# A change to a kernel

A Trainium2 kernel in Tile. Each change is traced through the code before it is run; then its result is given, and at the end why.

## The inputs

From the reference program:

~~~python
D_MODEL = 2048
BATCH = 1
SEQ = 256
DEPTH = 1
GRID_W = 64
CTX_LEN = 256
N_MOD = 6
SSD_HEAD_DIM = 64
SSD_HEADS = 32
SSD_WIDTH = SSD_HEADS * SSD_HEAD_DIM
SSD_GROUPS = 4
SSD_HPG = SSD_HEADS // SSD_GROUPS
SSD_STATE = 128
SSD_BC = SSD_GROUPS * SSD_STATE
SSD_CHUNK = 128
CONV_W = 4
CONV_PAD_LEFT = 2
LRU_WIDTH = D_MODEL
LRU_HEADS = 16
LRU_HEAD_DIM = LRU_WIDTH // LRU_HEADS
LRU_C = 8.0
FFN_HIDDEN = ((8 * D_MODEL + 2) // 3 + 255) // 256 * 256
IN_SIZES = (SSD_WIDTH, SSD_WIDTH, SSD_BC, SSD_BC, 2 * SSD_HEADS, LRU_WIDTH, LRU_WIDTH)
IN_COLS = sum(IN_SIZES)
IN_SPLITS = tuple(int(s) for s in np.cumsum(IN_SIZES)[:-1])
EPS = 1e-6
kernel_name = "hybrid_ssd_rglru_prefix_dit_block"
_first_inputs = setup_inputs
_narrow_inputs = setup_inputs
~~~

The reference program's inputs, by name, type and shape:

~~~text
x: float32 [1, 256, 2048]
c: float32 [1, 2048]
ctx: float32 [1, 256, 2048]
c_ctx: float32 [2048]
w_ada: float32 [1, 2048, 12288]
b_ada: float32 [1, 12288]
norm_mix: float32 [1, 2048]
norm_ffn: float32 [1, 2048]
w_in: float32 [1, 2048, 9280]
ssd_conv_w: float32 [1, 4, 3072]
ssd_conv_b: float32 [1, 3072]
ssd_dt_bias: float32 [1, 2, 32]
ssd_a_log: float32 [1, 2, 32]
ssd_d: float32 [1, 32]
ssd_norm: float32 [1, 2048]
w_out_ssd: float32 [1, 2048, 2048]
lru_conv_w: float32 [1, 4, 2048]
lru_conv_b: float32 [1, 2048]
lru_w_a: float32 [1, 2, 16, 128, 128]
lru_b_a: float32 [1, 2, 2048]
lru_w_x: float32 [1, 2, 16, 128, 128]
lru_b_x: float32 [1, 2, 2048]
lru_lambda: float32 [1, 2, 2048]
w_out_lru: float32 [1, 2048, 2048]
w_gate: float32 [1, 2048, 4096]
b_gate: float32 [1, 4096]
w_o: float32 [1, 2048, 2048]
ffn_w13: float32 [1, 2048, 11264]
ffn_w2: float32 [1, 5632, 2048]
final_norm: float32 [2048]
~~~

## The kernel

This version passes the check below. Parts that the changes do not touch are left out, as marked.

~~~python
# ... lines 1 to 3 stand in the diff
from concourse import mybir
from concourse._compat import with_exitstack
F32 = mybir.dt.float32
F32R = mybir.dt.float32r
AF = mybir.ActivationFunctionType
ALU = mybir.AluOpType
PSUM = bass.MemoryType.PSUM
P = 128
D = 2048
KT = D // P
T = 256
NH = 32
NG = 4
GRID_W = 64
ROWS = T // GRID_W
FH = 5632
FT = FH // P
# ... lines 21 to 26 stand in the diff
    ("lba", 32), ("lbx", 32), ("lam", 32), ("bgate", 32), ("c", 16), ("cc", 16),
]
COL = {}
_n = 0
for _k, _w in _COLS:
    COL[_k] = _n
# ... lines 33 to 46 stand in the diff
    cp = ctx.enter_context(tc.tile_pool(name="cp", bufs=1))
    wp = ctx.enter_context(tc.tile_pool(name="wp", bufs=4))
    tp = ctx.enter_context(tc.tile_pool(name="tp", bufs=2))
    big = ctx.enter_context(tc.tile_pool(name="big", bufs=1))
    pp = ctx.enter_context(tc.tile_pool(name="pp", bufs=2, space=PSUM))
    V = cp.tile([P, NCOL], F32, name="V")
    nc.sync.dma_start(V, vec)
    K = cp.tile([P, 3 * P + 2], F32, name="K")
    nc.sync.dma_start(K, cst)
    ident, mU, mL, sel = K[:, 0:P], K[:, P:2 * P], K[:, 2 * P:3 * P], K[:, 3 * P:3 * P + 2]
    DV = cp.tile([64, 2], F32, name="DV")
# ... lines 58 to 63 stand in the diff
    def col(name, i=0, n=1):
        o = COL[name] + i
        return V[:, o:o + n]
    T1 = big.tile([P, KT, 2 * T], F32R, name="T1")
    T2 = big.tile([P, KT, 2 * T], F32R, name="T2")
    yD = tc.dram_tile([KT, P, T], F32, name="yD")
# ... lines 70 to 75 stand in the diff
        return ps_tile("mm", name, 3)
    def lru_ps(name):
        return ps_tile("lru", name, 2)
    def ssd_ps(name):
        return ps_tile("ssd", name, 3)
# ... lines 81 to 87 stand in the diff
        dve.tensor_tensor(b, a, a, ALU.mult)
        dve.tensor_scalar(c, b, 1.0 / 17, None, ALU.mult)
        for k in (15, 13, 11, 9, 7, 5, 3):
            dve.scalar_tensor_tensor(c, c, 1.0 / k, b, ALU.add, ALU.mult)
        dve.scalar_tensor_tensor(a, c, 1.0, a, ALU.add, ALU.mult)
        dve.tensor_scalar(b, x, 0.0, None, ALU.max)
        dve.scalar_tensor_tensor(dst, a, 2.0, b, ALU.mult, ALU.add)
    def prep(job):
        job.w = []
        for k0 in range(0, job.kts, KP):
            n = min(KP, job.kts - k0)
            raw = wp.tile([P, KP, P], F32, tag="raw", name="raw", bufs=4)
            nc.sync.dma_start(raw[:, :n, :job.m], job.src[:, k0:k0 + n, :])
            if job.m < P:
                dve.memset(raw[:, :n, job.m:], 0.0)
            h = wp.tile([P, KP, P], F32R, tag="wh", name="wh", bufs=4)
            l = wp.tile([P, KP, P], F32R, tag="wl", name="wl", bufs=4)
# ... lines 105 to 110 stand in the diff
        for k in range(job.kts):
            h, l = job.w[k // KP]
            wh, wl = h[:, k % KP, :], l[:, k % KP, :]
            s, e = k == 0, k == last
            if job.mode == "both":
                pe.matmul(ps, wh, T1[:, k, :], start=s, stop=False)
                pe.matmul(ps, wh, T2[:, k, :], start=False, stop=False)
                pe.matmul(ps, wl, T1[:, k, :], start=False, stop=e)
            elif job.mode == "lat":
                pe.matmul(ps[:, :T], wh, T1[:, k, :T], start=s, stop=False)
                pe.matmul(ps[:, :T], wh, T2[:, k, :T], start=False, stop=False)
                pe.matmul(ps[:, :T], wl, T1[:, k, :T], start=False, stop=e)
            else:
                a = job.act(k)
                pe.matmul(ps, wh, a, start=s, stop=False, skip_group_check=True)
# ... lines 126 to 139 stand in the diff
        dve.tensor_tensor(t, ps[:, :T], t, ALU.add)
        return t
    def split(dst, src):
        act.copy(dst[:, :T], src)
# ... lines 144 to 206 stand in the diff
            act.copy(pad[:, 1, 2:2 + T], ps[:, T:])
        else:
            act.copy(pad[:, :nseq, 2:2 + T], ps[:, :nseq * T].rearrange("p (s t) -> p s t", s=nseq))
# ... lines 210 to 218 stand in the diff
    def gate_job(n):
# ... lines 220 to 281 stand in the diff
        wt = sd["wt"] = dk.tile([P, 7, 64], F32, name="wt")
        dec = sd["dec"] = dk.tile([P, 64], F32, name="dec")
        with tc.tile_pool(name="dp", bufs=1) as dp:
            x, t0, t1, t2, dt = (dp.tile([64, 2 * T], F32, name=f"dt{i}") for i in range(5))
# ... lines 286 to 292 stand in the diff
            on = ones[:64]
            o2 = t0
            dve.memset(o2, 1.0)
            ac = dp.tile([64, T], F32, name="ac")
            ex = dp.tile([64, P + T], F32, name="ex")
            f, b = slice(0, 32), slice(32, 64)
            def scan(o, i, n, pr):
                dve.tensor_tensor_scan(o, o2[pr, :n], i, 0.0, ALU.mult, ALU.add)
# ... lines 301 to 304 left out
            dve.memset(ex, 0.0)
            scan(ex[f, 0:P - 1][:, ::-1], da[f, 1:P][:, ::-1], P - 1, f)
            scan(ex[b, 1:P], da[b, P:2 * P - 1], P - 1, b)
            scan(ex[f, P:P + T - 1][:, ::-1], da[f, T + 1:2 * T][:, ::-1], T - 1, f)
            scan(ex[b, P + 1:P + T], da[b, T:2 * T - 1], T - 1, b)
# ... lines 310 to 316 stand in the diff
            pt = ssd_ps("pt")
            for i, src in enumerate((dt[:, 0:P], dt[:, P:T], ac[:, 0:P], ac[:, P:T],
                                     ex[:, 0:P], ex[:, P:2 * P], ex[:, 2 * P:])):
                pe.transpose(pt[:, 64 * i:64 * i + 64], src, ident[:64, :64])
            act.copy(wt.rearrange("p a b -> p (a b)"), pt[:, :7 * 64])
            dg = dp.tile([64, 64], F32, name="dg")
            dve.tensor_scalar(dg[f], ident[f, :64], ac[f, P - 1:P], None, ALU.mult)
# ... lines 324 to 335 stand in the diff
        def f(ps):
            gp = sd["gp"]
            Cm = sd["C"] = gp.tile([P, T], F32, tag="C", name="Cm", bufs=2)
            conv(ps, Cm.unsqueeze(1), col("cw", 4 * (20 + g), 4), col("cb", 20 + g), 1)
            sd["XS"] = gp.tile([P, 4, 2 * T], F32, tag="XS", name="XS", bufs=2)
        return f
    def xs_evac(g, t):
        def f(ps):
# ... lines 344 to 429 stand in the diff
                    for e in range(2):
# ... lines 431 to 485 stand in the diff
            act.activation(acc, t, AF.Square)
        else:
            act.activation(q, t, AF.Square)
            dve.tensor_tensor(acc, acc, q, ALU.add)
    def total_rstd(acc, name):
# ... lines 491 to 549 stand in the diff
            t = halves(ps, "wo")
# ... lines 551 to 574 stand in the diff
    def ffn_jobs(n):
# ... lines 576 to 606 stand in the diff
        return np.asarray(inputs[n])
    def ktiles(w):
        k, n = w.shape
        return w.reshape(k // P, P, n // P, P).transpose(2, 1, 0, 3)
    def chan(v, *lead):
        v = np.asarray(v)
        return v.reshape(-1, P).T
    w_in = a("w_in")[0]
    z, xs, bc, dt, xr, yr = np.split(w_in, [2048, 4096, 5120, 5184, 7232], axis=1)
    w_ada = a("w_ada")[0]
    sh, sc = w_ada[:, :D], w_ada[:, D:2 * D]
    def ada(w):
# ... lines 619 to 634 left out
    x = a("x")[0].T.reshape(KT, P, T)
    cx = a("ctx")[0].T.reshape(KT, P, T)
    wa, wx = a("lru_w_a")[0], a("lru_w_x")[0]
    return [
        np.concatenate([x, cx], axis=2).transpose(1, 0, 2),
# ... lines 640 to 646 stand in the diff
        ktiles(a("ffn_w13")[0]), ktiles(a("ffn_w2")[0]),
    ]
def kernel(**inputs):
    import numpy as _np
    import concourse.bacc as _bacc
    import concourse.tile as _tile
    from concourse import mybir as _mybir
# ... lines 654 to 656 left out
    for i, a in enumerate(_layout(inputs)):
        a = _np.ascontiguousarray(a)
        arrays[f"in_{i}_dram"] = a
        args.append(nc.dram_tensor(f"in_{i}_dram", a.shape, _mybir.dt.from_np(a.dtype), kind="ExternalInput").ap())
    args.append(nc.dram_tensor("out_0_dram", (P, KT, T), F32, kind="ExternalOutput").ap())
# ... lines 662 to 666 left out
~~~

## The check

Each version is built for the chip and then run in the instruction-level simulator with its race detector on. The run must end, and the outputs must be finite and agree with the reference within bounds. A version can fail by a data race, a semaphore race, a deadlock, NaN or inf, wrong values, a read of memory that it has not written, or a refusal by the build. The simulator fills memory that was never written with NaN and refuses most reads of bytes that still belong to an earlier tile. Tile gives a tile its slot at its first write; tiles of one tag take their slots in the order in which the code first writes them, while other ready work may be reordered; a deadlock over slots is found when the kernel is built.

## Change 1, to the kernel above

~~~diff
--- before.py
+++ after.py
@@ -1,3 +1,4 @@
+from collections import deque
 from contextlib import ExitStack
 import concourse.bass as bass
 import concourse.tile as tile
@@ -21,6 +22,7 @@
 EPS = 1e-6
 LRU_C = 8.0
 KP = 8
+N0 = 7
 _COLS = [
     ("nmix", 16), ("nffn", 16), ("fnorm", 16), ("ssdn", 16), ("bada", 96),
     ("cw", 96), ("cb", 24), ("dsk", 16), ("lcw", 64), ("lcb", 16),
@@ -33,14 +35,15 @@
     _n += _w
 NCOL = _n
 class Job:
-    def __init__(self, src, kts, mode, act, evac, m=P):
+    def __init__(self, src, kts, mode, act, evac, m=P, pre=None):
         self.src, self.kts, self.mode, self.act, self.evac, self.m = src, kts, mode, act, evac, m
+        self.pre = pre
         self.w = None
 @with_exitstack
 def hybrid_block(
     ctx: ExitStack, tc: tile.TileContext,
     xT, crow, vec, dtv, cst, w_ada_m, w_ada_r,
-    w_xr, w_xs, w_bc, w_dt, w_yr, w_z, w_gate, lru_w, w_os, w_ol, w_o, w13, w2, out,
+    w_x0, w_xr, w_xs, w_bc, w_dt, w_yr, w_z, w_gate, lru_w, w_os, w_ol, w_o, w13, w2, out,
 ):
     nc = tc.nc
     act, dve, pe = nc.scalar, nc.vector, nc.tensor
@@ -58,6 +61,7 @@
     nc.sync.dma_start(DV, dtv)
     ones = cp.tile([P, P], F32, name="ones")
     dve.memset(ones, 1.0)
+    junk = cp.tile([P, 1], F32, name="junk")
     epsb = cp.tile([P, 2], F32, name="epsb")
     dve.memset(epsb[:, 0:1], EPS)
     dve.memset(epsb[:, 1:2], 1e-30)
@@ -70,6 +74,13 @@
     rD = tc.dram_tile([KT, P, T], F32, name="rD")
     gD = tc.dram_tile([2 * KT, P, T], F32, name="gD")
     acD = tc.dram_tile([2, 2, NH, P], F32, name="acD")
+    prev = [None]
+    def fn(dst, src, func, **kw):
+        i = act.activation(dst, src, func, **kw).ins
+        if prev[0] is not None:
+            tc.add_manual_dep(i, prev[0].name, mybir.DependencyInfo(
+                mybir.DependencyClass.NoSync, mybir.DependencyReason.DATA), reason="table order")
+        prev[0] = i
     def ps_tile(tag, name, bufs):
         return pp.tile([P, 2 * T], F32, tag=tag, name=name, bufs=bufs)
     def mm_ps(name):
@@ -81,7 +92,7 @@
     def log1p_exp(dst, x, tmp):
         a, b, c = tmp
         dve.scalar_tensor_tensor(a, x, -1.0, x, ALU.mult, ALU.min)
-        act.activation(a, a, AF.Exp)
+        fn(a, a, AF.Exp)
         dve.tensor_scalar(b, a, 2.0, None, ALU.add)
         dve.reciprocal(c, b)
         dve.tensor_tensor(a, a, c, ALU.mult)
@@ -105,6 +116,8 @@
             act.copy(h[:, :n], raw[:, :n])
             dve.tensor_sub(l[:, :n], raw[:, :n], h[:, :n].bitcast(F32))
             job.w.append((h, l))
+        if job.pre:
+            job.pre()
     def product(job):
         ps = mm_ps("ps")
         last = job.kts - 1
@@ -126,14 +139,25 @@
                 pe.matmul(ps[:, T:], wl, a[:, :T], start=False, stop=e, skip_group_check=True)
         job.w = None
         job.evac(ps)
-    def run(jobs, ahead=2):
-        for j in jobs[:ahead]:
-            if j.w is None:
-                prep(j)
+    bg = deque()
+    def run(jobs, ahead=2, after=(), ada=(), every=1):
+        line = list(jobs) + list(after)
+        ada = deque(ada)
         for i, j in enumerate(jobs):
-            if i + ahead < len(jobs) and jobs[i + ahead].w is None:
-                prep(jobs[i + ahead])
+            for a in line[i:i + ahead + 1]:
+                if a.w is None:
+                    prep(a)
             product(j)
+            if i % every == every - 1 and ada:
+                ada_rest(ada.popleft())
+            for _ in range(2 if len(bg) > 7 else 1):
+                if bg:
+                    bg.popleft()()
+        for n in ada:
+            ada_rest(n)
+    def flush():
+        while bg:
+            bg.popleft()()
     def halves(ps, name):
         t = tp.tile([P, T], F32, tag="hv", name=name, bufs=4)
         act.copy(t, ps[:, T:])
@@ -144,63 +168,99 @@
         dve.tensor_sub(dst[:, T:], src, dst[:, :T].bitcast(F32))
     def rstd_of(ps, n, name):
         r = tp.tile([P, n], F32, tag="rstd", name=name, bufs=1)
-        act.activation(r, ps[:, :n], AF.Sqrt, bias=epsb[:, 0:1], scale=1.0 / D)
+        fn(r, ps[:, :n], AF.Sqrt, bias=epsb[:, 0:1], scale=1.0 / D)
         dve.reciprocal(r, r)
         return r
     MA = cp.tile([P, 4, KT], F32, name="MA")
-    SL = cp.tile([P, 32], F32, name="SL")
+    SL = cp.tile([P, 3, 32], F32, name="SL")
     with tc.tile_pool(name="st", bufs=1) as sp:
         X = sp.tile([P, KT, 2 * T], F32, name="X")
         for q in range(4):
             nc.sync.dma_start(X[:, 4 * q:4 * q + 4, :], xT[:, 4 * q:4 * q + 4, :])
         C = sp.tile([P, KT, 32], F32, name="C")
         dve.memset(C, 0.0)
-        act.activation(C[:, :, 0], col("c", 0, KT), AF.Silu)
-        act.activation(C[:, :, 1], col("cc", 0, KT), AF.Silu)
+        fn(C[:, :, 0], col("c", 0, KT), AF.Silu)
+        fn(C[:, :, 1], col("cc", 0, KT), AF.Silu)
         lt = [sp.tile([P, 32], F32, name=f"lt{i}") for i in range(4)]
         dve.tensor_scalar(lt[3], col("lam", 0, 32), -1.0, None, ALU.mult)
-        log1p_exp(SL, lt[3], lt[:3])
-        dve.tensor_scalar(SL, SL, -LRU_C, None, ALU.mult)
-        ssq = lru_ps("ssq")
-        for k in range(KT):
+        log1p_exp(lt[3], lt[3], lt[:3])
+        for i, m in enumerate((-LRU_C, -2 * LRU_C, LRU_C)):
+            dve.tensor_scalar(SL[:, i, :], lt[3], m, None, ALU.mult)
+        acc = sp.tile([P, 2 * T], F32, name="acc")
+        act.activation(acc, X[:, 0, :], AF.Square)
+        for k in range(1, KT):
             sq = sp.tile([P, 2 * T], F32, tag="sq", name="sq", bufs=2)
             act.activation(sq, X[:, k, :], AF.Square)
-            pe.matmul(ssq, ones, sq, start=k == 0, stop=k == KT - 1)
+            dve.tensor_tensor(acc, acc, sq, ALU.add)
+        ssq = lru_ps("ssq")
+        pe.matmul(ssq, ones, acc, start=True, stop=True)
         r1 = rstd_of(ssq, 2 * T, "r1")
-        for k in range(KT):
-            dve.tensor_tensor(X[:, k, :], X[:, k, :], r1, ALU.mult)
-        for j in range(KT):
-            pa = ssd_ps("pa")
+        ras = {}
+        def ada_mix(j):
+            pa = lru_ps("pa")
             for q in range(4):
-                w = sp.tile([P, 4, 2 * P], F32, tag="wa", name="wa", bufs=5)
+                w = sp.tile([P, 4, 2 * P], F32, tag="wa", name="wa", bufs=7)
                 nc.sync.dma_start(w, w_ada_m[j, :, 4 * q:4 * q + 4, :])
                 for g in range(4):
                     pe.matmul(pa[32 * g:32 * g + 32, :2 * P], C[:, 4 * q + g, :], w[:, g, :],
                               start=q == 0, stop=q == 3, tile_position=(0, 32 * g))
-            ra = sp.tile([P, 2 * P], F32, tag="ra", name="ra", bufs=2)
+            ra = ras[j] = sp.tile([P, 2 * P], F32, tag="ra", name="ra", bufs=3)
             act.copy(ra, pa[:, :2 * P])
+        def modulated(j):
+            dve.tensor_tensor(X[:, j, :], X[:, j, :], r1, ALU.mult)
+            ra = ras.pop(j)
             pb = lru_ps("pb")
-            pe.matmul(pb[:, 0:2], ra[:, :P], sel, start=True, stop=True)
-            pe.matmul(pb[:, 2:4], ra[:, P:], sel, start=True, stop=True)
-            dve.tensor_scalar(MA[:, 2:4, j], pb[:, 2:4], col("bada", j), None, ALU.add)
-            dve.tensor_scalar(MA[:, 0:2, j], pb[:, 0:2], col("bada", KT + j), 1.0, ALU.add, ALU.add)
-            dve.tensor_scalar(MA[:, 0:2, j], MA[:, 0:2, j], col("nmix", j), None, ALU.mult)
-            tt = sp.tile([P, 2 * T], F32, tag="tt", name="tt", bufs=2)
+            pe.transpose(pb[:, :P], ra[:, :P], ident)
+            pe.transpose(pb[:, P:2 * P], ra[:, P:], ident)
+            m = sp.tile([P, 2, 2], F32, tag="m", name="m", bufs=2)
+            dve.tensor_reduce(m, pb[:, :2 * P].rearrange("p (s g w) -> p s w g", s=2, g=4)[:, :, 0:2, :],
+                              mybir.AxisListType.X, ALU.add)
+            dve.tensor_scalar(MA[:, 2:4, j], m[:, 1, :], col("bada", j), None, ALU.add)
+            dve.tensor_scalar(m[:, 0, :], m[:, 0, :], col("bada", KT + j), 1.0, ALU.add, ALU.add)
+            dve.tensor_scalar(MA[:, 0:2, j], m[:, 0, :], col("nmix", j), None, ALU.mult)
+            tt = sp.tile([P, 2 * T], F32, tag="sq", name="tt", bufs=2)
             for s in range(2):
                 sl = slice(s * T, s * T + T)
                 sc, sh = MA[:, s, j:j + 1], MA[:, 2 + s, j:j + 1]
                 act.activation(T1[:, j, sl], X[:, j, sl], AF.Identity, bias=sh, scale=sc)
                 dve.tensor_scalar(tt[:, sl], X[:, j, sl], sc, sh, ALU.mult, ALU.add)
             dve.tensor_sub(T2[:, j, :], tt, T1[:, j, :].bitcast(F32))
+        ps0 = [mm_ps("ps0") for _ in range(3)] + [lru_ps("ps0")] + [ssd_ps("ps0") for _ in range(3)]
+        def slice_prep(k):
+            raw = wp.tile([P, KP, P], F32, tag="raw", name="raw0", bufs=4)
+            nc.sync.dma_start(raw[:, :N0], w_x0[k])
+            h = wp.tile([P, KP, P], F32R, tag="wh", name="wh0", bufs=4)
+            l = wp.tile([P, KP, P], F32R, tag="wl", name="wl0", bufs=4)
+            act.copy(h[:, :N0], raw[:, :N0])
+            dve.tensor_sub(l[:, :N0], raw[:, :N0], h[:, :N0].bitcast(F32))
+            return h, l
+        ada_mix(0)
+        ada_mix(1)
+        modulated(0)
+        for k in range(KT):
+            h, l = slice_prep(k)
+            if k + 2 < KT:
+                ada_mix(k + 2)
+            if k + 1 < KT:
+                modulated(k + 1)
+            for n in range(N0):
+                pe.matmul(ps0[n], h[:, n, :], T1[:, k, :], start=k == 0, stop=False)
+                pe.matmul(ps0[n], h[:, n, :], T2[:, k, :], start=False, stop=False)
+                pe.matmul(ps0[n], l[:, n, :], T1[:, k, :], start=False, stop=k == KT - 1)
+    for k in range(KT):
+        nc.gpsimd.dma_start(yD[k], T1[:, k, :T].bitcast(F32))
+        nc.gpsimd.dma_start(rD[k], T2[:, k, :T].bitcast(F32))
     ap_stack = ExitStack()
     ap = ap_stack.enter_context(tc.tile_pool(name="ap", bufs=1))
-    pads = [ap.tile([P, 2, T + 4], F32, name=f"pad{i}") for i in range(2)]
-    for p_ in pads:
-        dve.memset(p_, 0.0)
-    npad = [0]
+    sq1 = ap.tile([P, T], F32, name="sq1")
+    pads = []
+    def new_pads(pool, n):
+        pads[:] = [pool.tile([P, 2, T + 4], F32, name=f"pad{i}") for i in range(n)]
+        for p_ in pads:
+            dve.memset(p_, 0.0)
     def conv(ps, dst, w, b, nseq, colmajor=False):
-        pad = pads[npad[0] % 2]
-        npad[0] += 1
+        pad = pads[0]
+        pads.append(pads.pop(0))
         if colmajor:
             act.copy(pad[:, 0, 2:2 + T].rearrange("p (c r) -> p r c", r=ROWS),
                      ps[:, :T].rearrange("p (r c) -> p r c", r=ROWS))
@@ -210,9 +270,25 @@
         dve.tensor_scalar(dst, pad[:, :nseq, 0:T], w[:, 0:1], b, ALU.mult, ALU.add)
         for k in range(1, 4):
             dve.scalar_tensor_tensor(dst, pad[:, :nseq, k:k + T], w[:, k:k + 1], dst, ALU.mult, ALU.add)
+    MR = cp.tile([P, 64], F32, name="MR")
+    MP = cp.tile([P, 64, 2], F32, name="MP")
+    sc = cp.tile([P, D], F32, name="sc")
+    nc.sync.dma_start(sc, crow.partition_broadcast(P))
+    fn(sc, sc, AF.Silu)
+    def ada_rest(n):
+        for h in range(2):
+            raw = wp.tile([P, KP, P], F32, tag="raw", name="rawa", bufs=4)
+            rv = raw.rearrange("p a b -> p (a b)")
+            nc.sync.dma_start(rv, w_ada_r[n, :, h * 1024:h * 1024 + 1024])
+            dve.scalar_tensor_tensor(rv, rv, 1.0, sc[:, h * 1024:h * 1024 + 1024], ALU.mult, ALU.mult,
+                                     accum_out=MP[:, n, h:h + 1])
+        if n % 16 == 15:
+            s = slice(n - 15, n + 1)
+            dve.tensor_tensor(MR[:, s], MP[:, s, 0], MP[:, s, 1], ALU.add)
+            dve.tensor_tensor(MR[:, s], MR[:, s], col("bada", 32 + n - 15, 16), ALU.add)
     def gate_evac(n):
         def f(ps):
-            t = ap.tile([P, T], F32, tag="gt", name="gt", bufs=3)
+            t = ap.tile([P, T], F32, tag="ld", name="gt", bufs=4)
             act.copy(t, ps[:, :T])
             nc.gpsimd.dma_start(gD[n], t)
         return f
@@ -220,62 +296,76 @@
         return Job(w_gate[n], KT, "lat", None, gate_evac(n))
     lru_stack = ExitStack()
     lp = lru_stack.enter_context(tc.tile_pool(name="lp", bufs=1))
+    new_pads(lp, 3)
     xcs = {}
     def lru_batch(tiles):
-        n = len(tiles)
-        R = lp.tile([P, 2, 2, 2 * T], F32, tag="R", name="R")
-        I = lp.tile([P, 2, 2, 2 * T], F32, tag="I", name="I")
-        A = lp.tile([P, 2, 2, 2 * T], F32, tag="A", name="A")
-        E = lp.tile([P, 2, 2, 2 * T], F32, tag="E", name="E")
-        for a, t in enumerate(tiles):
-            w = lp.tile([P, 4, P], F32, tag="lw", name="lw", bufs=2)
-            nc.gpsimd.dma_start(w, lru_w[t])
-            for d in range(2):
-                for g, (dst, bn) in enumerate(((R, "lba"), (I, "lbx"))):
-                    ps = lru_ps("lg")
-                    pe.matmul(ps, w[:, 2 * d + g, :], xcs[t], start=True, stop=True)
-                    act.activation(dst[:, a, d, :], ps, AF.Sigmoid, bias=col(bn, 16 * d + t))
-        ls = cp.tile([P, 2, 2, 2], F32, tag="ls", name="ls", bufs=2)
-        for a, t in enumerate(tiles):
-            for d in range(2):
-                s = SL[:, 16 * d + t:16 * d + t + 1]
-                dve.tensor_scalar(ls[:, a, d, 0:1], s, 2.0, None, ALU.mult)
-                dve.tensor_scalar(ls[:, a, d, 1:2], s, -1.0, None, ALU.mult)
-                act.activation(A[:, a, d, :], R[:, a, d, :], AF.Exp, scale=s)
-                act.activation(E[:, a, d, :], R[:, a, d, :], AF.Exp, scale=ls[:, a, d, 0:1])
-                act.activation(R[:, a, d, :], R[:, a, d, :], AF.Tanh, scale=ls[:, a, d, 1:2])
-        dve.scalar_tensor_tensor(E, E, 1.0, R, ALU.add, ALU.mult)
-        act.activation(E, E, AF.Sqrt, bias=epsb[:, 1:2])
-        for a, t in enumerate(tiles):
-            dve.tensor_tensor(I[:, a], I[:, a], xcs[t].unsqueeze(1).broadcast_to([P, 2, 2 * T]), ALU.mult)
-        dve.tensor_tensor(I, I, E, ALU.mult)
-        for a, t in enumerate(tiles):
-            lat, con = slice(0, T), slice(T, 2 * T)
-            dve.tensor_tensor_scan(R[:, a, 0, con], A[:, a, 0, con], I[:, a, 0, con], 0.0, ALU.mult, ALU.add)
-            dve.tensor_tensor_scan(R[:, a, 0, lat], A[:, a, 0, lat], I[:, a, 0, lat],
-                                   R[:, a, 0, 2 * T - 1:2 * T], ALU.mult, ALU.add)
-            dve.tensor_tensor_scan(R[:, a, 1, ::-1], A[:, a, 1, ::-1], I[:, a, 1, ::-1], 0.0, ALU.mult, ALU.add)
-            ro = lp.tile([P, T], F32, tag="ro", name="ro", bufs=2)
-            dve.tensor_tensor(ro.rearrange("p (r c) -> p c r", r=ROWS),
-                              R[:, a, 0, lat].rearrange("p (c r) -> p c r", r=ROWS),
-                              R[:, a, 1, lat].rearrange("p (c r) -> p c r", r=ROWS), ALU.add)
-            nc.gpsimd.dma_start(rD[t], ro)
-            del xcs[t]
+        st = {}
+        def gates(a):
+            def f():
+                if a == 0:
+                    st["R"] = lp.tile([P, 2, 2, 2 * T], F32, tag="R", name="R")
+                    st["I"] = lp.tile([P, 2, 2, 2 * T], F32, tag="I", name="I")
+                t = tiles[a]
+                w = lp.tile([P, 4, P], F32, tag="lw", name="lw", bufs=2)
+                nc.gpsimd.dma_start(w, lru_w[t])
+                for d in range(2):
+                    for g, (dst, bn) in enumerate((("R", "lba"), ("I", "lbx"))):
+                        ps = lru_ps("lg")
+                        pe.matmul(ps, w[:, 2 * d + g, :], xcs[t], start=True, stop=True)
+                        fn(st[dst][:, a, d, :], ps, AF.Sigmoid, bias=col(bn, 16 * d + t))
+            return f
+        def decays():
+            R = st["R"]
+            A = st["A"] = lp.tile([P, 2, 2, 2 * T], F32, tag="A", name="A")
+            E = st["E"] = lp.tile([P, 2, 2, 2 * T], F32, tag="E", name="E")
+            for a, t in enumerate(tiles):
+                for d in range(2):
+                    n = 16 * d + t
+                    fn(A[:, a, d, :], R[:, a, d, :], AF.Exp, scale=SL[:, 0, n:n + 1])
+                    fn(E[:, a, d, :], R[:, a, d, :], AF.Exp, scale=SL[:, 1, n:n + 1])
+                    fn(R[:, a, d, :], R[:, a, d, :], AF.Tanh, scale=SL[:, 2, n:n + 1])
+            dve.scalar_tensor_tensor(E, E, 1.0, R, ALU.add, ALU.mult)
+            I = st["I"]
+            for a, t in enumerate(tiles):
+                dve.tensor_tensor(I[:, a], I[:, a], xcs[t].unsqueeze(1).broadcast_to([P, 2, 2 * T]), ALU.mult)
+        def scans():
+            R, I, A, E = (st[k] for k in "RIAE")
+            fn(E, E, AF.Sqrt, bias=epsb[:, 1:2])
+            dve.tensor_tensor(I, I, E, ALU.mult)
+            for a, t in enumerate(tiles):
+                lat, con = slice(0, T), slice(T, 2 * T)
+                dve.tensor_tensor_scan(R[:, a, 0, con], A[:, a, 0, con], I[:, a, 0, con], 0.0, ALU.mult, ALU.add)
+                dve.tensor_tensor_scan(R[:, a, 0, lat], A[:, a, 0, lat], I[:, a, 0, lat],
+                                       R[:, a, 0, 2 * T - 1:2 * T], ALU.mult, ALU.add)
+                dve.tensor_tensor_scan(R[:, a, 1, ::-1], A[:, a, 1, ::-1], I[:, a, 1, ::-1], 0.0, ALU.mult, ALU.add)
+                ro = lp.tile([P, T], F32, tag="ro", name="ro", bufs=2)
+                dve.tensor_tensor(ro.rearrange("p (r c) -> p c r", r=ROWS),
+                                  R[:, a, 0, lat].rearrange("p (c r) -> p c r", r=ROWS),
+                                  R[:, a, 1, lat].rearrange("p (c r) -> p c r", r=ROWS), ALU.add)
+                nc.gpsimd.dma_start(rD[t], ro)
+                del xcs[t]
+        return [gates(0), gates(1), decays, scans]
     def xr_evac(t):
         def f(ps):
-            xc = lp.tile([P, 2 * T], F32, tag="xc", name="xc", bufs=4)
+            xc = lp.tile([P, 2 * T], F32, tag="xc", name="xc", bufs=7)
             conv(ps, xc.rearrange("p (s t) -> p s t", s=2), col("lcw", 4 * t, 4), col("lcb", t), 2, colmajor=True)
             xcs[t] = xc
             if t % 2:
-                lru_batch([t - 1, t])
+                bg.extend(lru_batch([t - 1, t]))
         return f
+    for t in range(N0):
+        xr_evac(t)(ps0[t])
+    ng = iter(range(2 * KT))
+    def gates_next(n):
+        return [gate_job(next(ng)) for _ in range(n)]
     jobs = []
-    for t in range(KT):
-        jobs.append(Job(w_xr[t], KT, "both", None, xr_evac(t)))
-        if t % 2:
-            jobs.append(gate_job(t // 2))
+    for t in range(N0, KT):
+        jobs += gates_next(2)
+        jobs.append(Job(w_xr[t - N0], KT, "both", None, xr_evac(t)))
+    jobs += gates_next(4)
     sd = {}
     def dt_evac(ps):
+        flush()
         lru_stack.close()
         sd["stack"] = ExitStack()
         dk = sd["stack"].enter_context(tc.tile_pool(name="dk", bufs=1))
@@ -286,7 +376,7 @@
             act.activation(x, ps[:64, :], AF.Identity, bias=DV[:, 0:1])
             log1p_exp(dt, x, (t0, t1, t2))
             na = dp.tile([64, 1], F32, name="na")
-            act.activation(na, DV[:, 1:2], AF.Exp)
+            fn(na, DV[:, 1:2], AF.Exp)
             dve.tensor_scalar(na, na, -1.0, None, ALU.mult)
             da = x
             dve.tensor_scalar(da, dt, na, None, ALU.mult)
@@ -310,7 +400,7 @@
             for c in range(2):
                 for d, pr in enumerate((f, b)):
                     nc.gpsimd.dma_start(acD[c, d], ac[pr, c * P:c * P + P])
-            act.activation(ex, ex, AF.Exp)
+            fn(ex, ex, AF.Exp)
             dve.tensor_tensor(ex[f, 0:P], ex[f, 0:P], dt[f, 0:P], ALU.mult)
             dve.tensor_tensor(ex[b, 0:P], ex[b, 0:P], dt[b, P:2 * P], ALU.mult)
             dve.tensor_tensor(ex[:, P:], ex[:, P:], dt[:, T:], ALU.mult)
@@ -324,12 +414,13 @@
             dve.tensor_scalar(dg[b], ident[b, :64], ac[b, P:P + 1], None, ALU.mult)
             pd = ssd_ps("pd")
             pe.matmul(pd[:, :64], on, dg, start=True, stop=True)
-            act.activation(dec, pd[:, :64], AF.Exp)
+            fn(dec, pd[:, :64], AF.Exp)
         sd["gp"] = sd["stack"].enter_context(tc.tile_pool(name="gp", bufs=1))
+        new_pads(sd["gp"], 2)
     def bs_evac(g):
         def f(ps):
             gp = sd["gp"]
-            B = sd["B"] = gp.tile([P, 2 * T], F32, tag="B", name="B", bufs=2)
+            B = sd["B"] = gp.tile([P, 2 * T], F32, tag="B", name="B", bufs=1)
             conv(ps, B.rearrange("p (s t) -> p s t", s=2), col("cw", 4 * (16 + g), 4), col("cb", 16 + g), 2)
         return f
     def cs_evac(g):
@@ -344,86 +435,96 @@
             i = 4 * g + t
             conv(ps, sd["XS"][:, t, :].rearrange("p (s t) -> p s t", s=2), col("cw", 4 * i, 4), col("cb", i), 2)
             if t == 3:
-                ssd_group(g)
+                bg.extend(ssd_group(g))
         return f
     def ssd_group(g):
         gp, wt, dec = sd["gp"], sd["wt"], sd["dec"]
         B, Cm, XS = sd["B"], sd["C"], sd["XS"]
-        for t in (B, Cm, XS):
-            act.activation(t, t, AF.Silu)
-        pb = ssd_ps("pB")
-        for q in range(4):
-            pe.transpose(pb[:, q * P:q * P + P], B[:, q * P:q * P + P], ident)
-        Bt = gp.tile([P, 4, P], F32, tag="Bt", name="Bt")
-        act.copy(Bt.rearrange("p a b -> p (a b)"), pb)
-        pc = ssd_ps("pC")
-        for c in range(2):
-            s = slice(c * P, c * P + P)
-            pe.matmul(pc[:, s], B[:, s], Cm[:, s], start=True, stop=True)
-        U = gp.tile([P, 2, P], F32, tag="U", name="U")
-        L = gp.tile([P, 2, P], F32, tag="L", name="L")
-        pcv = pc[:, :T].rearrange("p (c i) -> p c i", c=2)
-        dve.tensor_tensor(U, pcv, mU.unsqueeze(1).broadcast_to([P, 2, P]), ALU.mult)
-        dve.tensor_tensor(L, pcv, mL.unsqueeze(1).broadcast_to([P, 2, P]), ALU.mult)
         hs = (slice(8 * g, 8 * g + 8), slice(32 + 8 * g, 32 + 8 * g + 8))
-        def weighted(ps, blk, d, name):
-            o = gp.tile([P, 8, 64], F32, tag="xw", name=name, bufs=4)
-            dve.tensor_tensor(o, ps.rearrange("p (h c) -> p h c", h=8),
-                              wt[:, blk, hs[d]].unsqueeze(2).broadcast_to([P, 8, 64]), ALU.mult)
-            return o.rearrange("p h c -> p (h c)")
-        xt, xl, xc = [], [], [[], []]
-        for q in range(4):
-            px = ssd_ps("px")
-            for t in range(4):
-                pe.transpose(px[:, t * P:t * P + P], XS[:, t, q * P:q * P + P], ident)
-            if q < 2:
-                o = gp.tile([P, 4 * P], F32, tag="xt", name="xt", bufs=2)
-                act.copy(o, px)
-                xt.append(o)
-                xl.append(weighted(px, 4, q, "xl"))
-            else:
-                for d in range(2):
-                    xc[d].append(weighted(px, 3 + q, d, "xc"))
-        S = [[None, None], [None, None]]
-        for d in range(2):
-            p0 = ssd_ps("p0")
-            pe.matmul(p0, Bt[:, 2, :], xc[d][0], start=True, stop=False)
-            pe.matmul(p0, Bt[:, 3, :], xc[d][1], start=False, stop=True)
-            s0 = gp.tile([P, 4 * P], F32, tag="s0", name="s0", bufs=2)
-            act.copy(s0, p0)
-            p1 = ssd_ps("p1")
-            pe.matmul(p1, Bt[:, d, :], xl[d], start=True, stop=True)
-            s1 = gp.tile([P, 4 * P], F32, tag="s1", name="s1", bufs=2)
-            dve.tensor_tensor(s1.rearrange("p (h c) -> p h c", h=8), s0.rearrange("p (h c) -> p h c", h=8),
-                              dec[:, hs[d]].unsqueeze(2).broadcast_to([P, 8, 64]), ALU.mult)
-            dve.tensor_tensor(s1, p1, s1, ALU.add)
-            S[d][d], S[1 - d][d] = s0, s1
-        for u in range(2):
-            ys = []
-            for t in range(2):
-                ys.append(gp.tile([P, T], F32, tag="yt", name="yt", bufs=3))
+        st = {}
+        def heads(t):
+            return t.rearrange("p (h c) -> p h c", h=8)
+        def head_scale(t, d):
+            return t[:, hs[d]].unsqueeze(2).broadcast_to([P, 8, 64])
+        def products():
+            for t in (B, Cm, XS):
+                fn(t, t, AF.Silu)
+            pb = ssd_ps("pB")
+            for q in range(4):
+                pe.transpose(pb[:, q * P:q * P + P], B[:, q * P:q * P + P], ident)
+            Bt = st["Bt"] = gp.tile([P, 4, P], F32, tag="Bt", name="Bt")
+            act.copy(Bt.rearrange("p a b -> p (a b)"), pb)
+            pc = ssd_ps("pC")
             for c in range(2):
+                s = slice(c * P, c * P + P)
+                pe.matmul(pc[:, s], B[:, s], Cm[:, s], start=True, stop=True)
+            U = st["U"] = gp.tile([P, 2, P], F32, tag="U", name="U")
+            L = st["L"] = gp.tile([P, 2, P], F32, tag="L", name="L")
+            pcv = pc[:, :T].rearrange("p (c i) -> p c i", c=2)
+            dve.tensor_tensor(U, pcv, mU.unsqueeze(1).broadcast_to([P, 2, P]), ALU.mult)
+            dve.tensor_tensor(L, pcv, mL.unsqueeze(1).broadcast_to([P, 2, P]), ALU.mult)
+        def tokens(qs):
+            def weighted(ps, blk, d):
+                o = gp.tile([P, 4 * P], F32, tag="xw", name="xw", bufs=3)
+                dve.tensor_tensor(heads(o), heads(ps), head_scale(wt[:, blk], d), ALU.mult)
+                return o
+            def f():
+                for q in qs:
+                    px = ssd_ps("px")
+                    for t in range(4):
+                        pe.transpose(px[:, t * P:t * P + P], XS[:, t, q * P:q * P + P], ident)
+                    if q < 2:
+                        o = st["xt", q] = gp.tile([P, 4 * P], F32, tag="xt", name="xt", bufs=2)
+                        act.copy(o, px)
+                        st["xl", q] = weighted(px, 4, q)
+                    else:
+                        for d in range(2):
+                            st["xc", d, q - 2] = weighted(px, 3 + q, d)
+            return f
+        def context_states():
+            for d in range(2):
+                p0 = ssd_ps("p0")
+                pe.matmul(p0, st["Bt"][:, 2, :], st["xc", d, 0], start=True, stop=False)
+                pe.matmul(p0, st["Bt"][:, 3, :], st["xc", d, 1], start=False, stop=True)
+                s0 = gp.tile([P, 4 * P], F32, tag="s0", name="s0", bufs=2)
+                act.copy(s0, p0)
+                st["S", d, d] = s0
+        def carried_states():
+            for d in range(2):
+                p1 = ssd_ps("p1")
+                pe.matmul(p1, st["Bt"][:, d, :], st["xl", d], start=True, stop=True)
+                s1 = gp.tile([P, 4 * P], F32, tag="s1", name="s1", bufs=2)
+                dve.tensor_tensor(heads(s1), heads(st["S", d, d]), head_scale(dec, d), ALU.mult)
+                dve.tensor_tensor(s1, p1, s1, ALU.add)
+                st["S", 1 - d, d] = s1
+        def unit(u, c):
+            def f():
+                if c == 0:
+                    for t in range(2):
+                        st["y", t] = gp.tile([P, T], F32, tag="yt", name="yt", bufs=2)
+                U, L = st["U"], st["L"]
+                h0 = 8 * g + 4 * u
                 cs = slice(c * P, c * P + P)
                 AC = gp.tile([P, 2, 4, P], F32, tag="AC", name="AC", bufs=2)
-                h0 = 8 * g + 4 * u
                 nc.gpsimd.dma_start(AC.rearrange("p d h i -> p d (h i)"),
                                     acD[c, :, h0:h0 + 4, :].rearrange("d h i -> d (h i)").partition_broadcast(P))
                 CE = gp.tile([P, 2, 4, P], F32, tag="CE", name="CE", bufs=1)
-                act.activation(CE, AC, AF.Exp)
+                fn(CE, AC, AF.Exp)
                 CEv = CE.rearrange("p d h i -> p (d h) i")
                 dve.tensor_tensor(CEv, CEv, Cm[:, cs].unsqueeze(1).broadcast_to([P, 8, P]), ALU.mult)
-                E = gp.tile([P, 4, P], F32, tag="E", name="E", bufs=2)
+                E = gp.tile([P, 4, P], F32, tag="E", name="E", bufs=1)
                 G = gp.tile([P, 4, P], F32, tag="G", name="G", bufs=1)
                 for h in range(4):
-                    hh = 8 * g + 4 * u + h
-                    hb = 32 + hh
-                    dve.tensor_scalar(E[:, h], AC[:, 0, h], wt[:, 2 + c, hh:hh + 1], None, ALU.subtract)
+                    hf, hb = h0 + h, 32 + h0 + h
+                    dve.tensor_scalar(E[:, h], AC[:, 0, h], wt[:, 2 + c, hf:hf + 1], None, ALU.subtract)
                     dve.scalar_tensor_tensor(E[:, h], AC[:, 1, h], wt[:, 2 + c, hb:hb + 1], E[:, h],
                                              ALU.subtract, ALU.min)
-                    dve.tensor_scalar(G[:, h], U[:, c], wt[:, c, hh:hh + 1], None, ALU.mult)
+                fn(E, E, AF.Exp)
+                for h in range(4):
+                    hf, hb = h0 + h, 32 + h0 + h
+                    dve.tensor_scalar(G[:, h], U[:, c], wt[:, c, hf:hf + 1], None, ALU.mult)
                     dve.scalar_tensor_tensor(G[:, h], L[:, c], wt[:, c, hb:hb + 1], G[:, h],
                                              ALU.mult, ALU.add)
-                act.activation(E, E, AF.Exp)
                 dve.tensor_tensor(G, G, E, ALU.mult)
                 for t in range(2):
                     py = ssd_ps("py")
@@ -431,55 +532,25 @@
                         h = 2 * t + e
                         xs = slice((4 * u + h) * 64, (4 * u + h) * 64 + 64)
                         o = py[64 * e:64 * e + 64, :P]
-                        pe.matmul(o, xt[c][:, xs], G[:, h], start=True, stop=False)
-                        pe.matmul(o, S[c][0][:, xs], CE[:, 0, h], start=False, stop=False)
-                        pe.matmul(o, S[c][1][:, xs], CE[:, 1, h], start=False, stop=True)
+                        pe.matmul(o, st["xt", c][:, xs], G[:, h], start=True, stop=False)
+                        pe.matmul(o, st["S", c, 0][:, xs], CE[:, 0, h], start=False, stop=False)
+                        pe.matmul(o, st["S", c, 1][:, xs], CE[:, 1, h], start=False, stop=True)
                     i = 4 * g + 2 * u + t
-                    dve.scalar_tensor_tensor(ys[t][:, cs], XS[:, 2 * u + t, cs], col("dsk", i), py[:, :P],
+                    dve.scalar_tensor_tensor(st["y", t][:, cs], XS[:, 2 * u + t, cs], col("dsk", i), py[:, :P],
                                              ALU.mult, ALU.add)
-            for t in range(2):
-                nc.gpsimd.dma_start(yD[4 * g + 2 * u + t], ys[t])
+                    if c:
+                        nc.gpsimd.dma_start(yD[i], st["y", t])
+            return f
+        return ([products, tokens((2, 3)), context_states, tokens((0, 1)), carried_states]
+                + [unit(u, c) for u in range(2) for c in range(2)])
     jobs.append(Job(w_dt, KT, "both", None, dt_evac, m=64))
-    ng = 8
+    jobs += gates_next(4)
     for g in range(NG):
         jobs.append(Job(w_bc[g], KT, "both", None, bs_evac(g)))
         jobs.append(Job(w_bc[4 + g], KT, "lat", None, cs_evac(g)))
         for t in range(4):
             jobs.append(Job(w_xs[4 * g + t], KT, "both", None, xs_evac(g, t)))
-            if g and t != 1:
-                jobs.append(gate_job(ng))
-                ng += 1
-    while ng < 32:
-        jobs.append(gate_job(ng))
-        ng += 1
-    run(jobs)
-    for k in range(KT):
-        dve.tensor_copy(T1[:, k, T:], T2[:, k, :T].bitcast(F32))
-    sd["stack"].close()
-    ap_stack.close()
-    qp = ctx.enter_context(tc.tile_pool(name="qp", bufs=1))
-    T3 = qp.tile([P, KT, 2 * T], F32R, name="T3")
-    sq1 = qp.tile([P, T], F32, name="sq1")
-    X2 = qp.tile([P, KT, T], F32, name="X2")
-    nc.sync.dma_start(X2, xT[:, :, :T])
-    sc = qp.tile([P, D], F32, name="sc")
-    nc.sync.dma_start(sc, crow.partition_broadcast(P))
-    act.activation(sc, sc, AF.Silu)
-    ld_stack = ExitStack()
-    ldp = ld_stack.enter_context(tc.tile_pool(name="ldp", bufs=4))
-    MR = cp.tile([P, 64], F32, name="MR")
-    MP = cp.tile([P, 64, 2], F32, name="MP")
-    def ada_rest(n):
-        for h in range(2):
-            raw = wp.tile([P, KP, P], F32, tag="raw", name="rawa", bufs=4)
-            rv = raw.rearrange("p a b -> p (a b)")
-            nc.sync.dma_start(rv, w_ada_r[n, :, h * 1024:h * 1024 + 1024])
-            dve.scalar_tensor_tensor(rv, rv, 1.0, sc[:, h * 1024:h * 1024 + 1024], ALU.mult, ALU.mult,
-                                     accum_out=MP[:, n, h:h + 1])
-        if n % 16 == 15:
-            s = slice(n - 15, n + 1)
-            dve.tensor_tensor(MR[:, s], MP[:, s, 0], MP[:, s, 1], ALU.add)
-            dve.tensor_tensor(MR[:, s], MR[:, s], col("bada", 32 + n - 15, 16), ALU.add)
+    jobs += gates_next(4)
     def square_sum(t, acc, first):
         q = tp.tile([P, T], F32, tag="sqt", name="sqt", bufs=2)
         if first:
@@ -491,59 +562,64 @@
         ps = lru_ps(name)
         pe.matmul(ps[:, :T], ones, acc, start=True, stop=True)
         return rstd_of(ps, T, name + "r")
-    def z_evac(i):
-        y = ldp.tile([P, T], F32, tag="ld", name="yl", bufs=4)
-        nc.gpsimd.dma_start(y, yD[i])
+    def loads(*srcs):
+        ts = []
+        def f():
+            for src in srcs:
+                t = ap.tile([P, T], F32, tag="ld", name="ldt", bufs=4)
+                nc.gpsimd.dma_start(t, src)
+                ts.append(t)
+        return ts, f
+    def z_job(i):
+        ys, pre = loads(yD[i])
         def f(ps):
             t = halves(ps, "zt")
-            act.activation(t, t, AF.Silu)
-            dve.tensor_tensor(t, t, y, ALU.mult)
+            fn(t, t, AF.Silu)
+            dve.tensor_tensor(t, t, ys[0], ALU.mult)
             square_sum(t, sq1, i == 0)
             g = col("ssdn", i)
             act.activation(T2[:, i, :T], t, AF.Copy, scale=g)
             dve.scalar_tensor_tensor(T2[:, i, T:], t, g, T2[:, i, :T].bitcast(F32), ALU.mult, ALU.subtract)
-        return f
-    def yr_evac(i):
-        r = ldp.tile([P, T], F32, tag="ld", name="rl", bufs=4)
-        nc.gpsimd.dma_start(r, rD[i])
+        return Job(w_z[i], KT, "packed", h_act, f, pre=pre)
+    def yr_job(i):
+        rs, pre = loads(rD[i])
         def f(ps):
             t = halves(ps, "yt")
-            act.activation(t, t, AF.Gelu_apprx_tanh)
-            dve.tensor_tensor(t, t, r, ALU.mult)
+            fn(t, t, AF.Gelu_apprx_tanh)
+            dve.tensor_tensor(t, t, rs[0], ALU.mult)
             split(T3[:, i, :], t)
-        return f
+        return Job(w_yr[i], KT, "packed", h_act, f, pre=pre)
     def h_act(k):
         return T1[:, k, :]
-    jobs = []
-    for i in range(KT):
-        jobs.append(Job(w_yr[i], KT, "packed", h_act, yr_evac(i)))
-    for i in range(KT):
-        def f(ps, i=i, g=z_evac(i)):
-            g(ps)
-            ada_rest(i)
-        jobs.append(Job(w_z[i], KT, "packed", h_act, f))
-    run(jobs)
+    z_jobs = [z_job(i) for i in range(KT)]
+    yr_jobs = [yr_job(i) for i in range(KT)]
+    run(jobs, after=z_jobs, ada=range(32), every=2)
+    for k in range(KT):
+        dve.tensor_copy(T1[:, k, T:], T2[:, k, :T].bitcast(F32))
+    run(z_jobs, after=yr_jobs)
     rs1 = total_rstd(sq1, "rs1")
+    flush()
+    sd["stack"].close()
+    qp = ctx.enter_context(tc.tile_pool(name="qp", bufs=1, side="right"))
+    T3 = qp.tile([P, KT, 2 * T], F32R, name="T3")
+    X2 = qp.tile([P, KT, T], F32, name="X2")
+    nc.sync.dma_start(X2, xT[:, :, :T])
     def mix_jobs(n):
-        gs = ldp.tile([P, T], F32, tag="ld", name="gsl", bufs=4)
-        gr = ldp.tile([P, T], F32, tag="ld", name="grl", bufs=4)
-        nc.gpsimd.dma_start(gs, gD[n])
-        nc.gpsimd.dma_start(gr, gD[KT + n])
+        gg, pre = loads(gD[n], gD[KT + n])
         st = {}
         def fs(ps):
-            act.activation(gs, gs, AF.Sigmoid, bias=col("bgate", n))
-            act.activation(gr, gr, AF.Sigmoid, bias=col("bgate", KT + n))
+            gs, gr = gg
+            fn(gs, gs, AF.Sigmoid, bias=col("bgate", n))
+            fn(gr, gr, AF.Sigmoid, bias=col("bgate", KT + n))
             st["o"] = t = halves(ps, "os")
             dve.tensor_tensor(t, t, rs1, ALU.mult)
             dve.tensor_tensor(t, t, gs, ALU.mult)
         def fr(ps):
             t, o = halves(ps, "or"), st["o"]
-            dve.tensor_tensor(t, t, gr, ALU.mult)
+            dve.tensor_tensor(t, t, gg[1], ALU.mult)
             dve.tensor_tensor(t, t, o, ALU.add)
             split(T1[:, n, :], t)
-            ada_rest(16 + 2 * n)
-            ada_rest(17 + 2 * n)
-        return [Job(w_os[n], KT, "packed", lambda k: T2[:, k, :], fs),
+        return [Job(w_os[n], KT, "packed", lambda k: T2[:, k, :], fs, pre=pre),
                 Job(w_ol[n], KT, "packed", lambda k: T3[:, k, :], fr)]
     def wo_evac(i):
         def f(ps):
@@ -551,24 +627,12 @@
             dve.scalar_tensor_tensor(X2[:, i, :], t, MR[:, i:i + 1], X2[:, i, :], ALU.mult, ALU.add)
             square_sum(X2[:, i, :], sq1, i == 0)
         return f
-    jobs = []
+    mixj = []
     for n in range(KT):
-        jobs += mix_jobs(n)
+        mixj += mix_jobs(n)
     for i in range(KT):
-        jobs.append(Job(w_o[i], KT, "packed", h_act, wo_evac(i)))
-    run(jobs)
-    rs2 = total_rstd(sq1, "rs2")
-    sg = cp.tile([P, KT], F32, name="sg")
-    dve.tensor_scalar(sg, MR[:, 32:48], 1.0, None, ALU.add)
-    dve.tensor_tensor(sg, sg, col("nffn", 0, KT), ALU.mult)
-    for k in range(KT):
-        t = tp.tile([P, T], F32, tag="hv", name="h2", bufs=4)
-        dve.tensor_tensor(t, X2[:, k, :], rs2, ALU.mult)
-        dve.tensor_scalar(t, t, sg[:, k:k + 1], MR[:, 16 + k:17 + k], ALU.mult, ALU.add)
-        split(T1[:, k, :], t)
-    ld_stack.close()
-    fp = ctx.enter_context(tc.tile_pool(name="fp", bufs=1))
-    T4 = fp.tile([P, FT - 2 * KT, 2 * T], F32R, name="T4")
+        mixj.append(Job(w_o[i], KT, "packed", h_act, wo_evac(i)))
+    run(yr_jobs, after=mixj, ada=range(32, 40), every=2)
     def f_act(k):
         t = (T2, T3, T4)[k // KT]
         return t[:, k % KT, :]
@@ -576,31 +640,48 @@
         st = {}
         def fg(ps):
             st["g"] = t = halves(ps, "fg")
-            act.activation(t, t, AF.Silu)
+            fn(t, t, AF.Silu)
         def fu(ps):
             t = halves(ps, "fu")
             dve.tensor_tensor(t, t, st["g"], ALU.mult)
             split(f_act(n), t)
-            if n < 16:
-                ada_rest(48 + n)
         return [Job(w13[n], KT, "packed", h_act, fg), Job(w13[FT + n], KT, "packed", h_act, fu)]
     def w2_evac(i):
         def f(ps):
             t = halves(ps, "w2")
             dve.scalar_tensor_tensor(X2[:, i, :], t, MR[:, 48 + i:49 + i], X2[:, i, :], ALU.mult, ALU.add)
-            square_sum(X2[:, i, :], sq1, i == 0)
+            square_sum(X2[:, i, :], sq2, i == 0)
+            act.activation(X2[:, i, :], X2[:, i, :], AF.Copy, scale=col("fnorm", i))
         return f
-    jobs = []
+    ffnj = []
     for n in range(FT):
-        jobs += ffn_jobs(n)
+        ffnj += ffn_jobs(n)
     for i in range(KT):
-        jobs.append(Job(w2[i], FT, "packed", f_act, w2_evac(i)))
-    run(jobs)
-    rs3 = total_rstd(sq1, "rs3")
+        ffnj.append(Job(w2[i], FT, "packed", f_act, w2_evac(i)))
+    run(mixj[:2 * KT], after=mixj[2 * KT:], ada=range(40, 44), every=8)
+    fn(junk, epsb[:, 0:1], AF.Sqrt)
+    run(mixj[2 * KT:], after=ffnj, ada=range(44, 48), every=3)
+    sg = cp.tile([P, KT], F32, name="sg")
+    dve.tensor_scalar(sg, MR[:, 32:48], 1.0, None, ALU.add)
+    dve.tensor_tensor(sg, sg, col("nffn", 0, KT), ALU.mult)
+    rs2 = total_rstd(sq1, "rs2")
     for k in range(KT):
-        dve.scalar_tensor_tensor(X2[:, k, :], X2[:, k, :], col("fnorm", k), rs3, ALU.mult, ALU.mult)
-        if k % 4 == 3:
-            nc.sync.dma_start(out[:, k - 3:k + 1, :], X2[:, k - 3:k + 1, :])
+        t = tp.tile([P, T], F32, tag="hv", name="h2", bufs=4)
+        dve.scalar_tensor_tensor(t, X2[:, k, :], sg[:, k:k + 1], rs2, ALU.mult, ALU.mult)
+        sh = MR[:, 16 + k:17 + k]
+        act.activation(T1[:, k, :T], t, AF.Identity, bias=sh)
+        dve.scalar_tensor_tensor(T1[:, k, T:], t, sh, T1[:, k, :T].bitcast(F32), ALU.add, ALU.subtract)
+    ap_stack.close()
+    fp = ctx.enter_context(tc.tile_pool(name="fp", bufs=1))
+    T4 = fp.tile([P, FT - 2 * KT, 2 * T], F32R, name="T4")
+    sq2 = fp.tile([P, T], F32, name="sq2")
+    run(ffnj[:2 * FT], after=ffnj[2 * FT:], ada=range(48, 64), every=5)
+    fn(junk, epsb[:, 0:1], AF.Sqrt)
+    run(ffnj[2 * FT:])
+    rs3 = total_rstd(sq2, "rs3")
+    for k in range(0, KT, 4):
+        dve.tensor_tensor(X2[:, k:k + 4, :], X2[:, k:k + 4, :], rs3.unsqueeze(1).broadcast_to([P, 4, T]), ALU.mult)
+        (nc.sync, nc.gpsimd)[k // 4 % 2].dma_start(out[:, k:k + 4, :], X2[:, k:k + 4, :])
 def _layout(inputs):
     import numpy as np
     def a(n):
@@ -640,7 +721,7 @@
         a("c")[0], vec, dtv, cst,
         np.concatenate([ada(sc), ada(sh)], axis=3),
         w_ada[:, 2 * D:].T.reshape(64, P, D),
-        ktiles(xr), ktiles(xs), ktiles(bc), dt.reshape(KT, P, 64).transpose(1, 0, 2),
+        xr[:, :N0 * P].reshape(KT, P, N0, P), ktiles(xr[:, N0 * P:]), ktiles(xs), ktiles(bc), dt.reshape(KT, P, 64).transpose(1, 0, 2),
         ktiles(yr), ktiles(z), ktiles(a("w_gate")[0]),
         np.stack([wa[0], wx[0], wa[1], wx[1]], axis=2).transpose(0, 1, 2, 3),
         ktiles(a("w_out_ssd")[0]), ktiles(a("w_out_lru")[0]), ktiles(a("w_o")[0]),
~~~

### Trace

1. The hunks in order.
   - Import of deque, N0 = 7, `Job.pre`, argument `w_x0`, tile `junk`.
   - `fn`: an activation chained by NoSync edges.
   - `prep` calls `pre`. `run` gains `after`, `ada`, `every` and the queue `bg`, with `flush`.
   - `SL` becomes three planes. The sum of squares goes through `acc`.
   - `ada_mix`/`modulated` replace the column loop, with `pa` and `pb` both in tag lru. Seven `ps0` tiles accumulate during that loop.
   - yD and rD receive early copies of T1 and T2.
   - Pads move to lp/gp. Tag `ld` gets 4 slots, and `ada_rest` is moved up.
   - `lru_batch` and `ssd_group` return closures. B drops to 1 slot, xw to 3, yt to 2, E to 1.
   - Gate jobs come from the iterator `ng`.
   - z and yr jobs load yD/rD in `pre`. qp goes on the right side. The tail uses `sq2`.
   - The layout splits xr.

2. PSUM. Tags mm 3, lru 2, ssd 3 make 8 banks. `ps0` takes three mm, one lru, three ssd. First writes in lru run ssq, pa0, pa1, pb0, pa2, pb1, ps0[3], pa3, pb2. Is one lru slot enough once ps0[3] is open? `act.copy(ra, ...)` ends pa3 and the `tensor_reduce` ends pb2. Neither needs ps0[3], so the remaining slot passes between them and k = 0..15 proceeds.

3. Modulation operands. `pa` is written on four column tiles, M = 32 each, so all 128 partitions of columns 0:256 are covered. Each strip's group starts and stops in its own quadrant, and the Trainium skill's PSUM page makes has_written regions bank by quadrant. The two transposes into `pb` copy without accumulating, and the reduction over g takes w = 0:2 from four strips. The sum is the old `sel` product.

4. Input split. `w_x0[k]` is [128, 7, 128], entry [p,n,m] = xr[128k+p, 128n+m]. `raw[:, :N0]` takes 7 of 8 slices. `w_xr[t - N0]` covers t = 7..15 as 0..8. The indices agree.

5. Space in bytes, with small tiles rounded to 32: cp 13984, wp 49152, tp 8192, big 65536, together 136864. The sp pool has X 32768, C 2048, lt 512, acc 2048, sq 4096, wa 28672, ra 3072, m 64 = 73280, total 210144. The SSD phase adds ap 5120, dk 2048, gp 65600: 209632. The last phase adds qp 49152 and fp 25600: 211616. The Trainium skill's SBUF page leaves about 208 KiB, 212992 bytes. All three fit.

6. LRU queue. After t = 0..6, three batches put 12 closures in `bg`. xc has 7 slots. Two gate jobs pop two closures each, so batch 0 (gates, gates, decays, scans) is emitted before xc of t = 7 is first written. `dt_evac` calls `flush()` before `lru_stack.close()`, so no later closure reads lp tiles.

7. SSD queue. Each group appends 9. After g = 0 the queue is 9, then 7; the next five jobs bring it to 2; xs3 of g = 1 makes 11, then 9. So B of g = 2 is first written in code before `products` of g = 1 is emitted, with one slot. Is there a cycle? The conv into B(2) waits for `products(1)`, whose Silu and transposes use B(1), Cm(1), XS(1), Bt and ssd banks, none produced by B(2). Other ready work may pass the waiting write, so no cycle appears.

8. xw with 3 slots. `tokens((2, 3))` writes four: (d0,q2), (d1,q2), (d0,q3), (d1,q3). The fourth needs a slot. The first matmul of `context_states` reads only (d0,q2) and Bt, both available, so it frees one. The second matmul for d = 0 needs the third tile, already written. That closes too.

9. yD and rD. The early gpsimd copies are overwritten by `unit` and `scans`, and Tile orders DRAM tile accesses. After the run of `jobs`, `bg` holds 4 closures, popped at z products 0..3, while yD[15] is loaded at z product 13. Each load follows its writer.

10. gD. It is `dram_tile([2 * KT, P, T])`, 32 rows. Its only writer is `nc.gpsimd.dma_start(gD[n], t)` in `gate_evac`, one row per gate job. Jobs now come only from `gates_next`. Does the count reach 32?
   - `for t in range(N0, KT): jobs += gates_next(2)`: t = 7..15, 9 trips, 18 jobs, rows 0..17.
   - `jobs += gates_next(4)` after that loop: rows 18..21.
   - `jobs += gates_next(4)` after the `w_dt` job: rows 22..25.
   - `jobs += gates_next(4)` after the group loop, indented at the function level and so executed once: rows 26..29.
   The total is 30. The removed `while ng < 32` was what completed the rows. `ng` is not drawn from anywhere else in the printed lines.

11. Readers of gD. `mix_jobs(n)` calls `loads(gD[n], gD[KT + n])` for n = 0..15. n = 0 reads rows 0 and 16, n = 13 reads 13 and 29, all written. n = 14 reads row 30 and n = 15 reads row 31, which no instruction writes. The early fill covers only yD and rD. The loaded tile then goes through Sigmoid as `gr` into `gg[1]` and T1[:, 14, :], so the bytes matter to the output.

12. Remaining places. `sq1` is in ap, closed after rs2 is formed; `sq2` serves the tail. `junk` is only written. `ada` covers 0..63: 32 + 8 + 4 + 4 + 16, with leftovers drained at the end of each `run`. MR[:, 32:48] is complete before `sg`. No earlier fault appears.

13. Weighing. The slot and space questions close. The gate shortage is independent of schedule: the DMA loads of gD[30] and gD[31] should meet scratch DRAM that was never written. If the DMA itself were not stopped, NaN would follow through the sigmoid. The forecast is a read of unwritten memory, with NaN as the lesser alternative.

Verdict before the run: it reads memory that it has not written, or goes out of bounds (chance of passing: 4 in 100).

### Result

The version produced NaN or inf.

~~~text
NonfiniteError: gD_88 has 32768 nan elements, 100%
~~~

## Trying a fix

Steps 10 and 11 found this fault. The 32768 elements are 128 x 256, one row of `gD`, and 100% nan fits row 30 or 31. Two more gate jobs are needed; the last `gates_next(4)` can supply both and leaves every earlier job in place.

~~~diff
--- before.py
+++ after.py
@@ -551,5 +551,5 @@
         for t in range(4):
             jobs.append(Job(w_xs[4 * g + t], KT, "both", None, xs_evac(g, t)))
-    jobs += gates_next(4)
+    jobs += gates_next(6)
     def square_sum(t, acc, first):
         q = tp.tile([P, T], F32, tag="sqt", name="sqt", bufs=2)
~~~

The counts become 18 + 4 + 4 + 6 = 32, so the iterator is spent exactly and rows 30 and 31 are written before `mix_jobs` loads them. No tile is added and no space total changes. Two more products pop two more closures, so `bg` enters the z run with 2 instead of 4, and the 32 `ada` rows end two jobs earlier. The remaining risk is a fault in the feed-forward tail that the NaN stop hid. Chance of passing: 90 in 100.

The patched version passed the check.

The pass confirms the count of 32 gate rows and shows no fault in the tail that the NaN stop had hidden. "No tile is added" is false: each of the two added jobs takes a PSUM tile and an `ld` tile, though no slot is added. The 32 `ada` rows do not end earlier either: with `every=2` the last still follows the 64th job, which is now two jobs before the end of the run. The patch cures the fault and gives up no part of the change. The patched version was not run on a chip.

## Why change 1 failed

Every row must be written before it is loaded. That rule follows from the code and from the check's NaN fill. Before the change, the `while ng < 32` loop kept drawing gate jobs until all rows had one, whatever the group loop had drawn.

A chip would be harmed too. The gate projections for rows 30 and 31 are never computed, so whatever DRAM holds, passed through the sigmoid, scales the LRU term that `fr` adds into `T1[:, 14, :]` and `T1[:, 15, :]`.

The trace in hindsight. The cause was reached, but the reported kind was the one ranked second. Steps 10 and 11 decided it.

Step 13 is false where it says "The forecast is a read of unwritten memory, with NaN as the lesser alternative": the check reported `NonfiniteError`, so the unwritten DRAM row surfaced as NaN.

The space totals 210144, 209632 and 211616 recount correctly. The patched version keeps the PSUM tags, the one-slot B and the three-slot xw and is built without a deadlock over slots, which settles steps 2, 7 and 8. No second fault showed.

To carry over. When a loop that ran until all rows were done is replaced by fixed draws from an iterator, add up the draws and compare the total with the rows the later loads read.
